# A change to a kernel

A Trainium2 kernel in raw Bass. Each change is traced through the code before it is run; then its result is given, and at the end why.

## The inputs

From the reference program:

~~~python
D_MODEL = 1024
BATCH = 1
SEQ = 256
DEPTH = 1
PLE_DIM = 256
EPS = 1e-6
GLA_HEADS = 4
GLA_DK = D_MODEL // 2 // GLA_HEADS
GLA_DV = D_MODEL // GLA_HEADS
GLA_RANK = 16
GLA_TAU = 16.0
GLA_CHUNK = 64
GLA_QK_W = GLA_HEADS * GLA_DK
GLA_V_W = GLA_HEADS * GLA_DV
ATT_GROUPS = ((128, 1), (512, 4), (2048, 16))
ATT_HEADS_PER_GROUP = 4
ATT_HEAD_DIM = 128
N_ATT_GROUPS = len(ATT_GROUPS)
N_ATT_HEADS = N_ATT_GROUPS * ATT_HEADS_PER_GROUP
ATT_W = ATT_HEADS_PER_GROUP * ATT_HEAD_DIM
ATT_BLOCK = 128
REL_BUCKETS = 32
REL_MAX_DIST = 2048
D_FF = 4 * D_MODEL
NEG_INF = -1e30
SPLIT_SIZES = (GLA_QK_W, GLA_QK_W, GLA_V_W, GLA_V_W, GLA_RANK,
               N_ATT_GROUPS * 3 * ATT_W, 2 * D_MODEL)
IN_COLS = sum(SPLIT_SIZES)
DEPTH_2 = 2
CHUNK = 64
N_MIXERS = 2
N_CONV_LAYERS = (DEPTH_2 + 1) // 2
N_MLA_LAYERS = DEPTH_2 // 2
D_FF_2 = 2816
FFN_RES_WEIGHT = 0.5
CONV_WIDTH = 31
N_HEADS = 8
QK_NOPE = 128
QK_ROPE = 64
V_HEAD = 128
Q_LORA = 512
KV_LORA = 256
Q_BLOCK = 128
def setup_inputs(seed=0):
    out = dict(first_inputs(seed))
    for name, value in second_inputs(seed + 1).items():
        if name != "x":
            out[name + "_2"] = value
    return out
def setup_inputs(seed=0):
    import zlib
    import numpy as np
    out = dict(_drawn_inputs(seed))
    spreads = {}
    factors = {'ln1': 3.483,
     'b_a': 3.555,
     'gla_gn': 7.559,
     'ln2': 3.054,
     'ln3': 54.508,
     'ffn_norm1_2': 5.117,
     'mix_norm_2': 4.343,
     'ffn_norm2_2': 5.973,
     'conv_norm_2': 4.15,
     'mla_q_norm_2': 8.0,
     'mla_kv_norm_2': 8.0,
     'final_norm_2': 8.084}
    for name, (base, spread) in spreads.items():
        noise = np.random.default_rng([zlib.crc32(name.encode()), seed]).standard_normal(out[name].shape)
        drawn = base * np.exp(spread * noise) if base else spread * noise
        out[name] = __import__('jax').numpy.asarray(drawn.astype(out[name].dtype))
    for name, factor in factors.items():
        out[name] = (out[name] * factor).astype(out[name].dtype)
    return out
~~~

## The kernel

This version passes the check below. Parts that the changes do not touch are left out, as marked.

~~~python
from contextlib import ExitStack
import numpy as np
import concourse.bass as bass
from concourse import mybir
F32 = mybir.dt.float32
F32R = mybir.dt.float32r
BF16 = mybir.dt.bfloat16
I32 = mybir.dt.int32
ACT = mybir.ActivationFunctionType
ALU = mybir.AluOpType
AX_X = mybir.AxisListType.X
P = 128
D = 1024
T = 256
NT = T // P
NC = D // P
EPS = 1e-6
W = 256
RING = 8
# ... lines 20 to 48 left out
COPIES_ACT, COPIES_DVE, COPIES_POOL = COPIES[0:5], COPIES[5:12], COPIES[12:16]
SILENT = ("conv", "ffn1_up0", )
ATT_AT = {2: (64, 68, 72), 0: (32, 36, 44), 1: (40, 48, 56)}
GLA_AT = {("gla_k", 1): "z", ("gla_v", 0): "log", ("gla_v", 1): "cum", ("gla_v", 2): "q'", ("gla_v", 3): "kdec",
          ("att_q2", 0): "scores", ("att_q2", 1): "upd0", ("att_k2", 0): "upd2", ("att_k2", 1): "o",
# ... lines 54 to 59 stand in the diff
def bias_table():
    out = np.zeros((REL_BUCKETS + 1, ATT_G, BIAS_N), np.float32)
    exact = REL_BUCKETS // 2
    for g, (win, dil) in enumerate(ATT_GROUPS):
        for j in range(BIAS_N):
# ... lines 65 to 84 left out
def lin(const, coeff, i):
    return const if i is None or coeff == 0 else i * coeff + const
class Phase:
    def __init__(self, name, src, groups, kns, moving, evac, layout="F", width=W, loop=None):
        self.name, self.src, self.groups, self.kns = name, src, groups, kns
        self.moving, self.evac, self.layout, self.width, self.loop = moving, evac, layout, width, loop
        self.k0 = [sum(kns[:j]) for j in range(len(kns))]
    def segments(self):
        if self.loop is None:
            yield list(range(self.groups)), None
# ... lines 95 to 98 left out
        yield list(range(first + per * turns, self.groups)), None
    def halves(self, g):
        return self.name in WIDE and (g < self.groups - 1 or self.evac[0] in ("keep", "keep_tok"))
    def block(self, g, j):
        return self.block0 + g * len(self.kns) + j
def program(nc, a, out):
    with ExitStack() as ctx:
        def sb(name, shape, dt=F32):
            return ctx.enter_context(nc.sbuf_tensor(name, shape, dt))
        def sem(name):
            return ctx.enter_context(nc.semaphore(name))
# ... lines 110 to 113 left out
        raw_guard = nc.sbuf_tensor("raw", [P, RING, 4, 2, W], F32)
        raw = raw_guard.__enter__()
        raw_guard.__exit__(None, None, None)
        wsplit = sb("wsplit", [P, RING, 4, 2, W], F32R)
# ... lines 118 to 134 left out
        rstd_tok = sb("rstd_tok", [P, NT])
# ... lines 136 to 162 left out
        ps = ctx.enter_context(nc.psum_tensor("ps", [P, 2, 2, 512], F32))
# ... lines 164 to 167 left out
        def unit(u):
            return units(u)[:, 0, :]
# ... lines 170 to 176 left out
        def cols(ap, at=0, width=W):
# ... lines 178 to 197 left out
        phases = []
# ... lines 199 to 221 left out
        for kind, g in (("pg", 0), ("pg", 1), ("pp", 0), ("pp", 1), ("pg", 2), ("pp", 2), ("pg", 3), ("pp", 3)):
            if kind == "pg":
                add(f"w_pg{g}", cols(a["w_pg"][0], g * W), 1, K8, from_xa, ("func", ACT.Sigmoid, 2 * g))
            else:
                add(f"w_pp{g}", cols(a["w_pp"][0], g * W), 1, [2], from_parts(16), ("ple", g))
        def ffn(w, i, nxt):
            add(f"{w}_up{i}", pair_cols(a[f"{w}_w1_2"][i], a[f"{w}_w3_2"][i]), 2 * FF2 // W, K8,
                from_parts(22) if (w, i) == ("ffn1", 0) else from_xa, ("swiglu",), loop=(2, 4, 4))
            if nxt is None:
# ... lines 231 to 249 left out
        add("ukv_nope", lora(ukv, 0, NOPE, NOPE + VH, 2), 4, [2], from_parts(8), ("keep", 32))
        add("ukv_v", lora(ukv, NOPE, VH, NOPE + VH, 2), 4, [2], from_parts(8), ("keep_tok", 40), layout="T")
        add("w_o", cols(a["mla_w_o_2"][0]), 4, K8, from_parts(0), ("resid", 1.0, gn["ffn_norm2_2"] + 8))
        ffn("ffn2", 1, None)
        by = {p.name: p for p in phases}
        blocks, nblk, ngrp, ngate, nkept, nlow = [], 0, 0, 0, 0, 0
        GATES = {"func": 1, "swiglu": 0.5, "glu": 0.5}
        for p in phases:
# ... lines 258 to 263 stand in the diff
            blocks += [(p, g, j) for g in range(p.groups) for j in range(len(p.kns))]
        moving, made = {}, 0
        for name, n in (("w_in", 8), ("ogla", 8), ("oatt", 4), ("mix", 8), ("mlp1", 8), ("mlp2", 32), ("w_pg", 8),
                        ("ple", 2), ("ffn1_up0", 8), ("ffn1_down0", 22), ("pw1", 8), ("conv", 8), ("ffn2_up0", 8),
                        ("ffn2_down0", 22), ("ffn1_up1", 8), ("ffn1_down1", 22), ("mla_a", 8), ("cq", 4),
# ... lines 269 to 271 left out
        source = {**{f"y_gla{g}": "ogla" for g in range(4)}, **{f"y_att{g}": "oatt" for g in range(4)}, "w_out": "mix", **{f"w_pp{g}": "ple" for g in range(4)}, **{f"w_pg{g}": "w_pg" for g in range(4)}, "pw2": "conv", "mla_kr": "mla_a",
                  "uq_nope": "cq", "uq_rope": "cq", "ukv_nope": "ckv", "ukv_v": "ckv", "w_o": "omla"}
        for p in phases:
            p.ready = moving[source.get(p.name, p.name if p.name in moving else "w_in")]
        after = {"w_out": "mlp1", "mlp2": "w_pg", "pw2": "ffn2_up0", "ffn1_down0": "pw1", "ffn2_down0": "ffn1_up1",
                 "ffn1_down1": "mla_a", "w_o": "ffn2_up1"}
# ... lines 278 to 292 left out
        conv_last = ps[:, 1 - by["pw1"].group0 % 2, 0, 0:T]
        def conv_out(i, c):
            return conv_last if (i, c) == (3, 1) else misc[:, i, c * T:(c + 1) * T]
        conv_ss = ps[:, by["pw1"].group0 % 2, 0, T:T + NT]
        conv_r = ps[:, 1 - by["pw1"].group0 % 2, 0, T:2 * T]
# ... lines 298 to 308 left out
        turned_q = [unit(48 + h) for h in range(MLA_H)]
        turned_k = [unit(56), unit(57)]
        MARK_ROWS = ((P // 2, 3 * P // 4), (0, P // 4))
        x_tok = flat(44, 8).rearrange("p (t n) -> p t n", t=NT)
        out_tok = flat(52, 8).rearrange("p (t n) -> p t n", t=NT)
        gain_row = flat(60, 4)
        xrow = flat(0, 8).rearrange("p (t n) -> p t n", t=NT)
# ... lines 316 to 347 left out
        copied_dve = sem("copied_dve")
        copied_pool = sem("copied_pool")
        conv_w_ready = sem("conv_w_ready")
        half_squared = sem("half_squared")
        conv_w_dve = sem("conv_w_dve")
# ... lines 353 to 358 stand in the diff
        ready = sem("ready")
        gate_in = sem("gate_in")
        gate_out = sem("gate_out")
        new_x = sem("new_x")
        squared = sem("squared")
        summed = sem("summed")
        norm_sum = sem("norm_sum")
# ... lines 366 to 372 stand in the diff
        turned = sem("turned")
        x_high = sem("x_high")
        x_copied = sem("x_copied")
        s_ha = sem("s_ha")
        s_ln1 = sem("s_ln1")
# ... lines 378 to 390 left out
        name_steps("pe", ["ln1T"] + [f"xT{c}" for c in range(4)]
                   + ["rstd", "gainT", "ha", "rel", "z", "cum", "scores", "koutT", "upd0", "upd1", "upd2", "o", "oT", "att0.qk0", "att0.qk"]
                   + [n for h in range(3) for n in (f"att{h}.pT", f"att{h}.pv", f"att{h + 1}.qk0", f"att{h + 1}.qk")]
                   + ["att3.pT", "att3.pv", "pT", "tapsT", "conv0", "conv1", "conv2", "conv3a", "conv3", "convr", "rope_k", "rope_q0", "rope_q1", "ckv.tokT"]
                   + heads(("qk", 0), ("pT", 2), ("pv", 3)) + ["ffn2_up1.tokT", "xtok0", "xtok1"])
        name_steps("dv", ["ln1", "ss", "diag", "ha_w", "gain", "ha", "rel", "z", "abs", "log", "b", "blast", "gla_in", "attn"]
# ... lines 397 to 399 left out
                   + ["rope_k", "rope_q0", "rope_q1"]
# ... lines 401 to 407 left out
        def dv_did(e, n):
            e.wait_ge(s_dv, order["dv"][n])
        def ac_did(e, n):
            e.wait_ge(s_ac, order["ac"][n])
        def locate(s):
            return blocks[s]
        block = ctx.enter_context(nc.Block())
        @block.sync
        def _(sp):
            for half, landed_x in ((0, s_x), (1, s_x2)):
                at = slice(half * D // 2, (half + 1) * D // 2)
                sp.dma_start(flat(0, 8).rearrange("p (t n) -> p t n", t=NT)[:, :, at],
                             a["x"][0].rearrange("(t p) n -> p t n", p=P)[:, :, at]).then_inc(landed_x, 16)
            def load(p, g, j, s0, i, per):
                if p.name == "w_o" and g == 3 and j == 0:
                    sp.wait_ge(used, by["uq_nope"].block0)
                    sp.dma_start(gain_row, a["final_norm_2"].partition_broadcast(P)).then_inc(s_gain_row, 16)
                if s0 >= RING:
                    sp.wait_ge(used, lin(s0 - RING + 1, RING, i))
                kn = p.kns[j]
                if p.evac[0] in ("swiglu", "glu"):
                    where = (lin(g // 2, per // 2, i), g % 2)
                else:
                    where = lin(g, per, i)
                pieces = p.src(where, p.k0[j], kn)
                for c, n, src in pieces:
                    sp.dma_start(raw[:, s0 % RING, 0:kn, 1, c:c + n], src).then_inc(raw_landed[s0 % RING], 16)
            for p in phases:
                for groups, turns in p.segments():
                    if turns is None:
                        for g in groups:
                            for j in range(len(p.kns)):
                                load(p, g, j, p.block(g, j), None, 0)
                    else:
                        with sp.Fori(0, turns) as i:
                            for g in groups:
                                for j in range(len(p.kns)):
                                    load(p, g, j, p.block(g, j), i, len(groups))
# ... lines 446 to 450 left out
        landed, tally = [], [0] * RING
        for s, (p, g, j) in enumerate(blocks):
            tally[s % RING] += 16 * len(p.src((0, 0) if p.evac[0] in ("swiglu", "glu") else 0, 0, 1))
            landed.append(tally[s % RING])
        @block.tensor
        def _(pe):
            mm = nc.tensor.matmul
            def product_group(p, g, i, per, first, part=None):
                bank = (p.group0 + g) % 2
                if p.group0 + g >= 2 and (part is None or 0 in part):
                    pe.wait_ge(val_done, lin(p.group0 + g - 1, per, i))
                nk = sum(p.kns)
                for j in range(len(p.kns)) if part is None else part:
                    kn = p.kns[j]
                    s = p.block(g, j)
                    slot = s % RING
                    F = p.layout == "F"
                    def operands(kk, c):
                        mov, w = p.moving(p.k0[j] + kk), wsplit[:, slot, kk, :, :]
# ... lines 470 to 473 left out
                    def high(kk, c, end):
                        mov, w, wh, _, mh, _ = operands(kk, c)
                        still, both = (wh, mov) if F else (mh, w)
                        return mm(ps[:, bank, c, :], still, both.rearrange("p h t -> p (h t)"),
                                  start=p.k0[j] + kk == 0, stop=end, skip_group_check=True)
                    def low(kk, c, end):
                        _, _, wh, wl, mh, ml = operands(kk, c)
                        still, moves = (wl, mh) if F else (ml, wh)
                        return mm(ps[:, bank, c, T:2 * T], still, moves, start=False, stop=end, skip_group_check=True)
# ... lines 483 to 488 stand in the diff
                    if rows and j % 2 == 0:
# ... lines 490 to 512 stand in the diff
                            st, en = k == 0, k == nk - 1
                            if p.halves(g):
                                high(kk, c, False)
                                last = low(kk, c, en)
# ... lines 517 to 519 left out
                            for n, (still, moves) in enumerate(terms):
                                last = mm(ps[:, bank, c, 0:T], still, moves, start=st and n == 0, stop=en and n == 2,
                                          skip_group_check=True)
                    last.then_inc(used, 1)
# ... lines 524 to 527 left out
            def conv_sum(early):
                q = pairs["conv"][0]
                if early:
                    pe.wait_ge(val_done, by["pw1"].group0 + 7)
                    pe.wait_ge(summed, q + 3)
                for c in range(1 if early else 2):
# ... lines 534 to 538 left out
                    for t in range(NT):
# ... lines 540 to 543 left out
            def idle_products(n):
                for _ in range(n):
                    mm(ps[:, by["pw1"].group0 % 2, 1, 0:T], ones[:, :], cos[:, :], start=True, stop=True,
                       skip_group_check=True)
            def conv_factors():
                dv_did(pe, "convdiag")
                for t in range(NT):
# ... lines 551 to 563 left out
            for _ in range(5):
                transpose_to(ps[:, 1, 1, 0:P], ident[:, :])
            pe.wait_ge(s_ln1, 16)
            transpose_to(ps[:, 0, 0, 0:NC], gain_rows[0:NC, :], NC).then_inc(s_pe, 1)
# ... lines 568 to 674 left out
            def attend(name, step, ng, qk, value, masked=False, par=0):
# ... lines 676 to 700 left out
                if step == "pv":
                    ac_did(pe, f"{name}.pT")
                    o = misc[:, 3, 0:T] if ng > 1 else ps[:, 1 - by["w_o"].group0 % 2, par % 2, 0:T]
# ... lines 704 to 706 left out
                    for g in range(ng):
                        for t in range(NT):
# ... lines 709 to 712 left out
            def att_head(h, step):
                if step == "qk":
                    if h == 0:
                        pe.wait_ge(kept, by["att_v1"].kept0 + 2)
                        dv_did(pe, "og")
                if step == "pv" and h:
                    dv_did(pe, f"att{h - 1}.o")
                attend(f"att{h}", step, ATT_G, lambda g: [(unit(ATT_AT[g][0] + h), unit(ATT_AT[g][1] + h))],
                       lambda g, t: unit(ATT_AT[g][2] + 2 * (h // 2) + t)[:, (h % 2) * P:(h % 2) * P + P])
# ... lines 722 to 736 left out
            def key_turn():
                pe.wait_ge(kept, by["mla_kr"].kept0 + 1)
                mm(misc[:, 2, 0:T], ropec[:, 1:1 + P], plain[:, 6, :], start=True, stop=True).then_inc(s_pe, 1)
            def query_turns():
                pe.wait_ge(kept, by["uq_rope"].kept0 + 2)
# ... lines 742 to 746 left out
            def mla_head(h, step):
                if step == "qk" and h in (0, 4):
                    pe.wait_ge(turned, 2 + h // 4)
                if step == "qk" and h >= 2:
# ... lines 751 to 757 stand in the diff
                       lambda g: [(plain[:, 20 + h, :], plain[:, 32 + h, :]),
                                  (turned_q[h], turned_k[h % 2])],
                       lambda g, t: plain[:, 40 + 2 * (h // 2) + t, (h % 2) * P:(h % 2) * P + P],
                       masked=True, par=h)
# ... lines 762 to 767 left out
            for p in phases:
                for groups, turns in p.segments():
                    if turns is not None:
                        with pe.Fori(0, turns) as i:
                            for g in groups:
                                product_group(p, g, i, len(groups), False)
                        continue
                    for g in groups:
                        if p.name == "ukv_v" and g < 3:
# ... lines 777 to 803 left out
                        if p.name == "mlp2" and g == 0:
                            pe.wait_ge(s_p, 16)
                            for k in range(2):
                                for t in range(NT):
                                    last = transpose_to(misc[:, 0, k * T + t * P:k * T + (t + 1) * P],
                                                        unit(64 + t)[:, k * P:(k + 1) * P])
# ... lines 810 to 837 left out
        def _(act):
            act_fn = nc.scalar.activation
# ... lines 840 to 845 left out
            def load_table(func):
                act_fn(idle[0:1, :], ident[0:1, 0:1], func)
# ... lines 848 to 850 left out
            def round_block(p, g, j, s0, i):
                slot, kn = s0 % RING, p.kns[j]
                act.wait_ge(raw_landed[slot], lin(landed[s0], 16, i))
                nc.scalar.copy(wsplit[:, slot, 0:kn, 0, 0:p.width], raw[:, slot, 0:kn, 1, 0:p.width]
                               ).then_inc(hi_done, 1)
# ... lines 856 to 871 left out
            def take_lohalf(p, g, i, per):
                G = p.group0 + g
                act.wait_ge(used, lin(p.block(g, len(p.kns) - 1) + 1, RING if i is not None else 0, i))
                if G >= 2:
                    act.wait_ge(val_done, lin(G - 1, per, i))
                nc.scalar.copy(lohalf[:, G % 2, :, :], ps[:, G % 2, :, T:2 * T]).then_inc(lohalf_done, 1)
            def square_pair(name, c, src):
# ... lines 879 to 885 left out
                if name == "ln_f":
                    for k in range(2):
                        last = act_fn(sq[:, q % 2, k, :], src[:, k, :], ACT.Square,
                                      scale=gain_sq[:, 2 * c + k:2 * c + k + 1])
                    last.then_inc(squared, 1)
                else:
                    act_fn(sq[:, q % 2, :, :], src, ACT.Square).then_inc(squared, 1)
            def norm_step(name, features=D):
# ... lines 894 to 897 left out
                last = act_fn(root[:, :], conv_ss if name == "conv" else misc[:, 3, 0:T], ACT.Sqrt, bias=consts[:, 2:3] if name == "ln_f" else consts[:, 0:1], scale=1.0 / features)
                last.then_inc(norm_root, 1)
            def evacuate(p, g, i, per):
                kind = p.evac[0]
                if p.halves(g):
                    take_lohalf(p, g, i, per)
                if kind == "func":
                    n = p.gate0 + g
                    act.wait_ge(gate_in, n + 1)
                    act_fn(units(p.evac[2] + 2 * g, 2), t1[:, :, :], p.evac[1]).then_inc(gate_out, 1)
                if kind in ("swiglu", "glu") and g % 2 == 0:
                    n = p.gate0 + g // 2
                    act.wait_ge(gate_in, lin(n + 1, per // 2, i))
                    act_fn(gated[:, :, :], t1[:, :, :], ACT.Silu if kind == "swiglu" else ACT.Sigmoid
                           ).then_inc(gate_out, 1)
                if kind in ("resid", "ple"):
                    c = p.evac[1] if kind == "ple" else g
                    if kind == "ple":
                        act.wait_ge(new_x, new_x_at["ln_f"] + c + 1)
                        for k in (2 * c, 2 * c + 1):
                            last = act_fn(parts[:, 22 + k, 0, :], x[:, k, :], ACT.Copy, scale=gain_both[:, k:k + 1])
                        last.then_inc(ple_high, 1)
                    square_pair(pair_of[p.name], c, x[:, 2 * c:2 * c + 2, :])
                if kind == "out":
                    for t in range(NT):
                        act.wait_ge(new_tok, 2 * g + t + 1)
                        act_fn(sq[:, g % 2, t, :], x_tok[:, t, g * W:(g + 1) * W], ACT.Square,
# ... lines 925 to 941 stand in the diff
                    step(act_fn(flat(28, 4), flat(28, 4), ACT.Exp, scale=-1.0))
                    nc.scalar.activation(flat(28, 4), flat(28, 4), ACT.Ln, bias=1.0).then_inc(s_ac, 1)
                    settle()
                if k == "cum":
                    dv_did(act, "b")
                    act_fn(flat(40, 4), flat(36, 4), ACT.Exp)
                    act_fn(flat(44, 4), flat(36, 4), ACT.Exp, scale=-1.0).then_inc(s_ac, 1)
                    settle()
                    dv_did(act, "blast")
                    act_fn(blast[:, :], blast[:, :], ACT.Exp)
                    act_fn(flat(48, 4), flat(48, 4), ACT.Exp).then_inc(s_ac, 1)
                    settle()
                if k == "scores":
                    pe_did(act, "koutT")
                    dv_did(act, "gla_in")
                    nc.scalar.copy(flat(40, 4), misc_flat[:, 1024:2048]).then_inc(s_ac, 1)
                    settle()
                if k == "o":
                    pe_did(act, "o")
                    for n in range(8):
                        last = act_fn(unit(n), misc_flat[:, n * GLA_DV:(n + 1) * GLA_DV], ACT.Square,
# ... lines 963 to 965 left out
                    act_fn(stat[:, 8:16], stat[:, 0:8], ACT.Sqrt, bias=consts[:, 0:1], scale=1.0 / GLA_DV
                           ).then_inc(s_ac, 1)
                    settle()
            def attend(name, ng, what, par=0):
                l0, l1, p0, p1, st = softmax_places(ng, par)
                if what == "exp":
                    dv_did(act, f"{name}.max")
                    o0, o1 = logit_banks(ng, par) if ng == 1 else (l0, l1)
                    act_fn(l0, o0, ACT.Exp, bias=st[:, 2:3], accum_out=st[:, 4:5])
                    act_fn(l1, o1, ACT.Exp, bias=st[:, 3:4], accum_out=st[:, 5:6]).then_inc(s_ac, 1)
# ... lines 976 to 984 left out
            load_table(ACT.Sqrt)
            dv_did(act, "ln1")
            for c in range(4):
                if c >= 2:
                    round_block(*locate(c - 2), c - 2, None)
                pe_did(act, f"xT{c}")
                for k in (2 * c, 2 * c + 1):
                    last = act_fn(xa[:, k, 0, :], misc[:, c, (k % 2) * T:(k % 2 + 1) * T], ACT.Copy,
                                  scale=gain[:, k:k + 1])
                last.then_inc(x_high, 1)
            round_block(*locate(2), 2, None)
# ... lines 996 to 1001 left out
            round_block(*locate(3), 3, None)
            copy_input(1)
            dv_did(act, "ss")
            act_fn(root_tok[:, :], half_tok[:, :], ACT.Sqrt, bias=consts[:, 0:1], scale=1.0 / D).then_inc(s_ac, 1)
            settle()
            round_block(*locate(4), 4, None)
            copy_input(2)
            copy_input(3)
            def angles():
                dv_did(act, "trig")
                act_fn(sin[:, :], gained[:, 0, :], ACT.Sin, scale=0.5)
# ... lines 1013 to 1018 stand in the diff
                            for g in groups:
                                for j in range(len(p.kns)):
                                    ahead(p, g, j, i)
                                evacuate(p, g, i, len(groups))
                        continue
                    for g in groups:
                        for j in range(len(p.kns)):
# ... lines 1026 to 1034 left out
                        if p.name == "w_pg0":
                            dv_did(act, "lnf_gain")
                            act_fn(gain_sq[:, :], gain_sq[:, :], ACT.Sqrt, bias=consts[:, 0:1]).then_inc(s_ac, 1)
                            settle()
                            load_table(ACT.Sigmoid)
                        if p.name == "ffn1_up0" and g == 18:
                            norm_step("ffn1_up0")
                        if p.name == "gates" and g % 2 == 1:
                            attend(f"att{g // 2}", ATT_G, "exp")
                        if p.name == "pw1" and g in (2, 4, 6):
# ... lines 1045 to 1054 stand in the diff
                            angles()
                        if p.name == "mla_a" and g == 2:
                            norm_step("cq", Q_LORA)
                        if p.name == "ukv_v" and g < 3:
                            attend(f"mla{g}", 1, "exp", g)
# ... lines 1060 to 1064 left out
                if p.name == "pw1":
# ... lines 1066 to 1069 left out
                    load_table(ACT.Sqrt)
                    pe_did(act, "conv3a")
                    act_fn(sq[:, q % 2, 0, :], conv_out(3, 0), ACT.Square).then_inc(half_squared, 1)
                    pe_did(act, "conv3")
                    act_fn(sq[:, q % 2, 1, :], conv_out(3, 1), ACT.Square).then_inc(squared, 1)
                    act.wait_ge(norm_sum, norms["conv"] + 1)
                    act_fn(root_tok[:, :], conv_ss, ACT.Sqrt, bias=consts[:, 0:1], scale=1.0 / D).then_inc(norm_root, 1)
                    for i in range(4):
                        for c in (2 * i, 2 * i + 1):
                            dv_did(act, "convn0a" if c == 0 else f"convn{i}")
                            at = GAIN_AT["conv_norm_2"] + c
                            last = act_fn(plain[:, c, :], plain[:, c, :], ACT.Silu, scale=gain[:, at:at + 1])
# ... lines 1082 to 1089 left out
                if p.name == "ukv_v":
# ... lines 1091 to 1094 left out
            dv_did(act, "outsum")
            act_fn(root_tok[:, :], half_tok[:, :], ACT.Sqrt, bias=consts[:, 0:1], scale=1.0 / D).then_inc(s_ac, 1)
            dv_did(act, "out")
            for h in range(2):
                part = out_tok[:, 1, h * D // 2:(h + 1) * D // 2]
                act_fn(part, part, ACT.Copy, scale=rstd_tok[:, 1:2]).then_inc(scaled_act, 1)
                act.wait_ge(scaled_act, h + 1)
                act.dma_start(out[0][P:T, h * D // 2:(h + 1) * D // 2], part).then_inc(s_out, 16)
        @block.vector
        def _(v):
# ... lines 1105 to 1109 left out
            def step(ins):
                mine[0] += 1
                ins.then_inc(dve, 1)
                v.wait_ge(dve, lin(mine[0], loop[1], loop[0]))
# ... lines 1114 to 1116 left out
            def keep(p, g, ins):
                ins.then_inc(kept, 1)
                v.wait_ge(kept, p.kept0 + g + 1)
            def rest_block(p, g, j, s0, i):
                slot, kn = s0 % RING, p.kns[j]
                v.wait_ge(hi_done, lin(s0 + 1, RING, i))
                TT(wsplit[:, slot, 0:kn, 1, 0:p.width], raw[:, slot, 0:kn, 1, 0:p.width],
                   wsplit[:, slot, 0:kn, 0, 0:p.width].bitcast(F32), ALU.subtract).then_inc(lo_done, 1)
# ... lines 1125 to 1131 stand in the diff
                    rest_block(p, o // len(p.kns), o % len(p.kns), s, i)
            def split_gained(dst, src, at, n, gain=gain):
                for c in range(n):
                    ins = TS(dst[:, c, 0, :], src[:, c, :], gain[:, at + c:at + c + 1], None, ALU.mult)
                step(ins)
                for c in range(n):
                    STT(dst[:, c, 1, :], src[:, c, :], gain[:, at + c:at + c + 1], dst[:, c, 0, :].bitcast(F32),
                        ALU.mult, ALU.subtract).then_inc(ready, 1)
                halves[0] += n
            def after_split():
                if halves[0]:
                    v.wait_ge(ready, lin(halves[0], halves[1], loop[0]))
            def split(dst, src, n):
                step(vec.tensor_copy(dst[:, :, 0, :], src))
                TT(dst[:, :, 1, :], src, dst[:, :, 0, :].bitcast(F32), ALU.subtract).then_inc(ready, n)
# ... lines 1147 to 1151 left out
            def evacuate(p, g, i, per):
                kind, nch, G = p.evac[0], p.width // P, p.group0 + g
                r2 = bcast(rstd[:, :], nch)
                total = ps[:, G % 2, 0:nch, 0:T]
                def taken():
                    if not p.halves(g):
                        v.sem_inc(val_done, 1)
                if p.halves(g):
                    v.wait_ge(lohalf_done, lin(p.low0 + g + 1, per, i))
                    after_split()
                    TT(val[:, :, :], total, lohalf[:, G % 2, :, :], ALU.add).then_inc(val_done, 1)
                    v.wait_ge(val_done, lin(G + 1, per, i))
                    total = val[:, :, :]
                else:
                    v.wait_ge(used, lin(p.block(g, len(p.kns) - 1) + 1, RING if i is not None else 0, i))
                    after_split()
                if kind == "keep":
                    r = rstd2 if p.name in ("ukv_nope",) else rstd
                    scale = p.evac[2] if len(p.evac) > 2 else 1.0
                    keep(p, g, STT(units(p.evac[1] + 2 * g, nch), total, scale, bcast(r[:, :], nch),
# ... lines 1172 to 1194 left out
                if kind in ("swiglu", "glu") and g % 2 == 0:
                    n = p.gate0 + g // 2
                    v.wait_ge(gate_out, lin(n, per // 2, i))
                    TT(t1[:, :, :], total, r2, ALU.mult).then_inc(gate_in, 1)
                    v.wait_ge(gate_in, lin(n + 1, per // 2, i))
                    taken()
                if kind in ("swiglu", "glu") and g % 2 == 1:
# ... lines 1202 to 1205 left out
                    v.wait_ge(gate_out, lin(n + 1, per // 2, i))
# ... lines 1207 to 1231 left out
                if kind == "times":
                    v.wait_ge(gate_out, by["gates"].gate0 + 8)
# ... lines 1234 to 1259 left out
                if kind == "resid":
                    xs = x[:, 2 * g:2 * g + 2, :]
                    if p.name == "mlp2" or "_down" in p.name:
# ... lines 1263 to 1266 left out
                        STT(xs, val[:, :, :], p.evac[1], xs, ALU.mult, ALU.add).then_inc(new_x, 1)
                        v.wait_ge(new_x, new_x_at[pair_of[p.name]] + g + 1)
                    else:
                        STT(xs, total, p.evac[1], xs, ALU.mult, ALU.add).then_inc(new_x, 1)
# ... lines 1271 to 1276 left out
                if kind == "ple":
                    c = p.evac[1]
                    v.wait_ge(gate_out, by[f"w_pg{c}"].gate0 + 1)
# ... lines 1280 to 1286 left out
            def ple_rest(c):
                v.wait_ge(ple_high, c + 1)
                for k in (2 * c, 2 * c + 1):
                    STT(parts[:, 22 + k, 1, :], x[:, k, :], gain_both[:, k:k + 1], parts[:, 22 + k, 0, :].bitcast(F32),
                        ALU.mult, ALU.subtract).then_inc(ready, 1)
                halves[0] += 2
            def conv_weights(c):
                if c == 0:
                    v.wait_ge(const_ready, 1)
                    v.wait_ge(used, by["ffn1_down0"].block0)
# ... lines 1297 to 1328 left out
            def gla_step(k):
# ... lines 1330 to 1380 left out
                if k in ("og0", "og1"):
                    if k == "og0":
                        v.wait_ge(gate_out, by["hr"].gate0 + 4)
# ... lines 1384 to 1426 left out
            def rope_queries(n):
                pe_did(v, f"rope_q{n}")
                v.wait_ge(turned, n + 1)
# ... lines 1430 to 1442 left out
            def low_input(c):
                v.wait_ge(x_high, c + 1)
                after_split()
                for k in (2 * c, 2 * c + 1):
                    STT(xa[:, k, 1, :], misc[:, c, (k % 2) * T:(k % 2 + 1) * T], gain[:, k:k + 1],
                        xa[:, k, 0, :].bitcast(F32), ALU.mult, ALU.subtract).then_inc(ready, 1)
# ... lines 1449 to 1488 left out
            for p in phases:
                if p.name == "pw1":
                    v.wait_ge(used, p.block0)
                for groups, turns in p.segments():
                    if turns is not None:
# ... lines 1494 to 1496 left out
                        with v.Fori(0, turns) as i:
                            loop[:] = [i, per_turn]
                            for g in groups:
                                for j in range(len(p.kns)):
                                    ahead(p, g, j, i)
                                evacuate(p, g, i, len(groups))
# ... lines 1503 to 1508 left out
                    for g in groups:
# ... lines 1510 to 1512 left out
                        for j in range(len(p.kns)):
                            if p.name in ("w_pg1", "w_pg2", "w_pg3") and j == 1 or p.evac[0] == "ple":
                                evacuate(p, g, None, 0)
# ... lines 1516 to 1518 left out
                            if (p.name, g, j) in PLE_REST:
                                ple_rest(PLE_REST.index((p.name, g, j)))
                            if p.name == "ffn1_down0" and (g, j) in TABLES_AT:
                                conv_weights(TABLES_AT.index((g, j)))
# ... lines 1523 to 1543 left out
                            if g == 7:
                                split(parts[:, 18:22, :, :], units(20, 4), 4)
                            attend(f"att{g // 2}", ATT_G, "norm")
                        if p.name == "ukv_v":
                            if g < 3:
# ... lines 1549 to 1555 stand in the diff
                            done("ple_in", vec.tensor_copy(units(66, 2), misc[:, 0, :].rearrange(
                                "p (k t) -> p k t", k=2)))
                        if p.name == "uq_rope" and g == 1:
                            norm_step("ckv", rstd2)
                            rope_keys()
# ... lines 1561 to 1570 left out
                        if (p.name, g) in TOKENS:
                            pe_did(v, f"{TOKENS[p.name, g]}.tokT")
                            step(vec.reciprocal(rstd_tok[:, :], misc[:, 3, T:T + NT]))
# ... lines 1574 to 1586 left out
                if p.name == "pw1":
                    v.wait_ge(norm_root, norms["conv"] + 1)
                    vec.reciprocal(rstd_tok[:, :], root_tok[:, :]).then_inc(norm_read, 1)
                    v.wait_ge(norm_read, norms["conv"] + 1)
                    for t in range(NT):
                        ins = TS(conv_diag[:, t, :], ident[:, :], rstd_tok[:, t:t + 1], None, ALU.mult)
# ... lines 1593 to 1595 left out
                    def scaled(i):
                        if i in (0, 3):
                            for c in range(2):
                                ins = TT(unit(2 * i + c), conv_out(i, c), rstd[:, :], ALU.mult)
# ... lines 1600 to 1608 left out
                    def rest_pair(i):
                        ac_did(v, f"convh{i}")
                        TT(parts[:, 16 + 2 * i:18 + 2 * i, 1, :], units(2 * i, 2),
                           parts[:, 16 + 2 * i:18 + 2 * i, 0, :].bitcast(F32), ALU.subtract).then_inc(ready, 2)
# ... lines 1613 to 1637 left out
            for h in range(2):
                part = out_tok[:, 0, h * D // 2:(h + 1) * D // 2]
                TS(part, part, rstd_tok[:, 0:1], None, ALU.mult).then_inc(scaled_dve, 1)
        @block.gpsimd
        def _(pl):
            gp = nc.gpsimd
            mine = [0]
            def step(ins):
                mine[0] += 1
                ins.then_inc(pool, 1)
                pl.wait_ge(pool, mine[0])
            step(gp.memset(ident[:, :], 0.0))
            step(gp.affine_select(out=ident[:, :], in_=ident[:, :], compare_op=ALU.not_equal, fill=1.0, base=0,
                                  pattern=[[-1, P]], channel_multiplier=1))
            pl.sem_inc(ident_ready, 1)
            step(gp.memset(relrow[REL_BUCKETS:REL_BUCKETS + 1, :], 1.0))
            step(gp.memset(consts[:, 0:1], EPS))
            step(gp.memset(consts[:, 1:2], TWO_PI / 4))
            step(gp.memset(consts[:, 2:3], EPS * EPS))
            step(gp.memset(ha, 1.0))
            step(gp.memset(wa2, 0.0))
            step(gp.memset(w_ha, 0.0))
            step(gp.memset(tri[:, :], 1.0 / 16.0))
            step(gp.affine_select(out=tri[:, :], in_=tri[:, :], compare_op=ALU.is_ge, fill=0.0, base=0,
                                  pattern=[[1, P]], channel_multiplier=-1))
            step(gp.memset(tri[0:GLA_CHUNK, GLA_CHUNK:P], 0.0))
            step(gp.memset(quad[:, :], 0.0))
            for q in range(4):
                step(gp.affine_select(out=quad[:, :], in_=quad[:, :], compare_op=ALU.not_equal, fill=1.0,
                                      base=-32 * q, pattern=[[-1, 32]], channel_multiplier=1))
            gp.memset(ones[:, :], 1.0).then_inc(const_ready, 1)
            def shift_copies(n):
                dv_did(pl, f"glu{n}")
                if n >= 2:
                    pe_did(pl, f"conv{n - 2}")
                for h, q in COPIES_POOL:
                    last = gp.tensor_copy(*shift_copy(n, h, q))
                last.then_inc(copied_pool, 1)
                pl.wait_ge(copied_pool, n + 1)
            def conv_weights(c):
                gp.tensor_tensor(conv_w(c), quad[:, :].unsqueeze(1).unsqueeze(1).to_broadcast([P, 8, 4, 32]),
                                 conv_taps(c), ALU.mult).then_inc(conv_w_ready, 1)
            def small_inputs():
                pl.wait_ge(used, 1)
                pl.dma_start(w_ha[:, :, 0:GLA_RANK], rows(w_in)[:, :, COL_HA:COL_HA + GLA_RANK]).then_inc(s_ha, 16)
                dv_did(pl, "ss")
                at = 0
                for name, n in GAINS:
                    v = a[name]
                    v = v if len(v.shape) == 1 else v.rearrange("a n -> (a n)")
                    if at:
                        pl.dma_start(gain_rows[at:at + n, :], v.rearrange("(c p) -> c p", p=P)).then_inc(s_rows, 16)
                    at += n
                for q in range(3):
                    pl.dma_start(wa2[32 * q:32 * q + GLA_RANK, :], a["w_a2"][0]).then_inc(s_setup, 16)
                pl.dma_start(wa2[96:97, :], a["b_a"]).then_inc(s_setup, 16)
                pl.dma_start(relrow[0:REL_BUCKETS, :], a["rel_bias"]).then_inc(s_setup, 16)
                pl.dma_start(onehot, a["bias_c"].rearrange("b g j -> b (g j)")).then_inc(s_setup, 16)
# ... lines 1696 to 1707 stand in the diff
                    for odd in range(2):
                        half = slice(odd * ROPE, (odd + 1) * ROPE)
# ... lines 1710 to 1715 stand in the diff
                    pl.dma_start(bias_dram.rearrange("g h j -> h g j"), relout.rearrange("h (g j) -> h g j", g=ATT_G)
                                 ).then_inc(s_rel, 16)
                    pl.wait_ge(s_rel, 16)
                    pe_did(pl, "z")
                    for h in range(ATT_H):
                        if h >= 2:
                            dv_did(pl, f"att{h - 2}.max")
                        src = bass.AP(bias_dram.tensor, h * BIAS_N,
                                      [[1, P], [ATT_H * BIAS_N, ATT_G], [1, T]])
                        pl.dma_start(sbias[:, h % 2, :, :], src).then_inc(s_bias[h % 2], 16)
                if name == "w_pg":
                    pe_did(pl, "att3.pv")
                    pl.dma_start(units(64, 2), a["p"][0, 0].rearrange("(t p) n -> p t n", p=P)).then_inc(s_p, 16)
                    step(gp.memset(dw_rows, 0.0))
                    dw = a["conv_w_dw_2"][0].rearrange("j (h g c) -> h g j c", h=2, c=32)
                    for h in range(2):
                        for m in range(8):
                            nt = min(4, CONV_W - 4 * m)
                            pl.dma_start(dw_rows[16 * m:16 * m + 16, h * P:h * P + 32 * nt].rearrange(
                                "g (j c) -> g j c", j=nt), dw[h, :, 4 * m:4 * m + nt, :]).then_inc(s_dw, 16)
                if name == "conv":
                    dv_did(pl, "taps")
                    pl.wait_ge(used, by["pw1"].block0)
                    for i in range(2):
                        gp.memset(shifted(i)[:, :, :, 0:CONV_W - 1], 0.0)
                        last = gp.memset(shifted(i)[:, :, :, SHIFTED - 3:SHIFTED], 0.0)
                    last.then_inc(pads_zero, 1)
                    pl.wait_ge(pads_zero, 1)
# ... lines 1744 to 1746 left out
                    pl.wait_ge(conv_w_ready, NC - 5)
                    shift_copies(1)
                if norms[name]:
                    pl.wait_ge(norm_sum, norms[name])
                if name == "mla_a":
                    step(gp.memset(units(48, MLA_H + 2), 0.0))
                    for odd, marks in enumerate(MARK_ROWS):
                        for t, r in enumerate(marks):
                            step(gp.memset(plain[r:r + 1, 48 + odd:48 + MLA_H:2, t * P:t * P + MLA_CHUNK], 1.0))
                            step(gp.memset(plain[r:r + 1, 56 + odd, t * P + MLA_CHUNK:(t + 1) * P], NEG))
# ... lines 1757 to 1760 left out
                for c in range(n):
                    q = q0 + c
                    pl.wait_ge(squared, q + 1)
                    if name == "conv" and c == 3:
                        pl.wait_ge(norm_sum, norms[name] + 1)
                        pl.sem_inc(summed, 1)
# ... lines 1767 to 1769 left out
                    else:
                        pl.wait_ge(summed, q)
                        step(gp.tensor_tensor(acc[:, 1, :], sq[:, q % 2, 0, :], sq[:, q % 2, 1, :], ALU.add))
                        gp.tensor_tensor(acc[:, 0, :], acc[:, 0, :], acc[:, 1, :], ALU.add).then_inc(summed, 1)
                    if name == "conv" and c < 2:
                        pl.wait_ge(summed, q + 1)
# ... lines 1776 to 1804 left out
~~~

## The check

Each version is built for the chip and then run in the instruction-level simulator with its race detector on. The run must end, and the outputs must be finite and agree with the reference within bounds. A version can fail by a data race, a semaphore race, a deadlock, NaN or inf, wrong values, a read of memory that it has not written, or a refusal by the build. The simulator fills memory that was never written with NaN and refuses most reads of bytes that still belong to an earlier tile.

## Change 1, to the kernel above

~~~diff
--- before.py
+++ after.py
@@ -54,6 +54,7 @@
           ("att_v2", 0): "on0", ("hr", 0): "on1", ("hr", 1): "oT", ("att_q0", 0): "og0", ("att_q0", 1): "og1"}
 WIDE = (["gla_q", "gla_k", "gla_v", "hr", "w_out", "mlp1", "mlp2", "pw2", "w_o"] + [f"att_{w}{g}" for w in "qkv" for g in range(3)]
         + [f"ffn{n}_{w}{i}" for n in (1, 2) for w in ("up", "down") for i in range(2)])
+POOL_REST = ("ukv_nope", "ukv_v")
 TOKENS = {("uq_nope", 1): "ckv", ("ffn2_up1", 1): "ffn2_up1"}
 TABLES_AT = [(0, 2), (0, 4), (0, 6), (1, 3), (1, 5)]
 PLE_REST = [("w_pp1", 0, 0), ("w_pg2", 0, 0), ("w_pg3", 0, 0)]
@@ -258,6 +259,7 @@
             p.block0, p.group0, p.gate0, p.kept0, p.low0 = nblk, ngrp, ngate, nkept, nlow
             nlow += sum(p.halves(g) for g in range(p.groups))
             nkept += p.groups if p.evac[0] in ("keep", "keep_tok") else 0
+            p.by_pool = sum(q.groups * len(q.kns) for q in phases[:phases.index(p)] if q.name in POOL_REST)
             nblk += p.groups * len(p.kns)
             ngrp += p.groups
             ngate += int(p.groups * GATES.get(p.evac[0], 0))
@@ -353,6 +355,7 @@
         raw_landed = [sem(f"raw_landed{i}") for i in range(RING)]
         hi_done = sem("hi_done")
         lo_done = sem("lo_done")
+        lo_pool = sem("lo_pool")
         used = sem("used")
         lohalf_done = sem("lohalf_done")
         val_done = sem("val_done")
@@ -366,7 +369,6 @@
         norm_root = sem("norm_root")
         norm_read = sem("norm_read")
         kept = sem("kept")
-        values_kept = sem("values_kept")
         const_ready = sem("const_ready")
         ple_high = sem("ple_high")
         ident_ready = sem("ident_ready")
@@ -483,6 +485,11 @@
                     places = [(kk, c) for kk in range(kn) for c in range(p.width // P)]
                     ends = j == len(p.kns) - 1
                     rows = p.halves(g) and not (first and (ends or p.name == "pw2"))
+                    def low_there():
+                        if p.name in POOL_REST:
+                            pe.wait_ge(lo_pool, p.by_pool + g + 1)
+                        else:
+                            pe.wait_ge(lo_done, lin(s - p.by_pool + 1, RING if i is not None else 0, i))
                     def input_there(kk, c):
                         if first and c == 0:
                             pe.wait_ge(ready, p.ready + p.k0[j] + kk + 1)
@@ -490,23 +497,23 @@
                         if F:
                             pe.wait_ge(hi_done, lin(s + 1, RING if i is not None else 0, i))
                         else:
-                            pe.wait_ge(lo_done, lin(s + 1, RING if i is not None else 0, i))
+                            low_there()
                         for kk, c in places:
                             input_there(kk, c)
                             high(kk, c, False)
                         if F:
-                            pe.wait_ge(lo_done, lin(s + 1, RING if i is not None else 0, i))
+                            low_there()
                         for kk, c in places:
                             last = low(kk, c, ends and kk == kn - 1)
                     elif rows:
-                        pe.wait_ge(lo_done, lin(s + 1, RING if i is not None else 0, i))
+                        low_there()
                         for kk, c in places:
                             input_there(kk, c)
                             low(kk, c, False)
                         for kk, c in places:
                             last = high(kk, c, ends and kk == kn - 1)
                     else:
-                        pe.wait_ge(lo_done, lin(s + 1, RING if i is not None else 0, i))
+                        low_there()
                         for kk, c in places:
                             k = p.k0[j] + kk
                             input_there(kk, c)
@@ -751,7 +758,7 @@
                     ac_did(pe, f"mla{h - 2}.exp")
                 if step == "pv":
                     if h < 2:
-                        pe.wait_ge(values_kept, 4)
+                        pe.wait_ge(kept, by["ukv_v"].kept0 + 4)
                     else:
                         pe.wait_ge(ready, by["w_o"].ready + h - 1)
                 attend(f"mla{h}", step, 1,
@@ -925,17 +932,6 @@
                                accum_out=sum_tok[:, t, g:g + 1]).then_inc(squared_tok, 1)
                 if kind == "keep_sq":
                     square_pair("cq" if g < 2 else "ckv", g % 2, units(2 * g, 2))
-            def keep_values(p, g):
-                G = p.group0 + g
-                act.wait_ge(used, p.block(g, len(p.kns) - 1) + 1)
-                dv_did(act, "rope_q1")
-                for t in range(NT):
-                    last = act_fn(unit(p.evac[1] + 2 * g + t), ps[:, G % 2, t, 0:T], ACT.Copy,
-                                  scale=rstd_tok[:, t:t + 1])
-                last.then_inc(values_kept, 1)
-                act.wait_ge(values_kept, g + 1)
-                act.wait_ge(val_done, G)
-                act.sem_inc(val_done, 1)
             def gla_step(k):
                 if k == "z":
                     dv_did(act, "abs")
@@ -1013,6 +1009,8 @@
                 act_fn(cos[:, :], gained[:, 1, :], ACT.Sin, scale=-0.5, bias=consts[:, 1:2]).then_inc(s_ac, 1)
                 settle()
             for p in phases:
+                if p.name == "ukv_nope":
+                    load_table(ACT.Exp)
                 for groups, turns in p.segments():
                     if turns is not None:
                         with act.Fori(0, turns) as i:
@@ -1045,10 +1043,7 @@
                             shift_copies(g // 2 - 1)
                         if p.evac[0] == "out" and g == 3:
                             load_table(ACT.Sqrt)
-                        if p.name == "ukv_v":
-                            keep_values(p, g)
-                        else:
-                            evacuate(p, g, None, 0)
+                        evacuate(p, g, None, 0)
                         if (p.name, g) in GLA_AT:
                             gla_step(GLA_AT[p.name, g])
                         if p.name == "att_v2" and g == 0:
@@ -1125,7 +1120,7 @@
             def ahead(p, g, j, i):
                 s = p.block(g, j) + REST_AHEAD
                 if i is None:
-                    if s < len(blocks):
+                    if s < len(blocks) and locate(s)[0].name not in POOL_REST:
                         rest_block(*locate(s), s, None)
                 else:
                     o = g * len(p.kns) + j + REST_AHEAD
@@ -1549,7 +1544,7 @@
                                 attend(f"mla{g}", 1, "max", par=g)
                             if 1 <= g < 3:
                                 attend(f"mla{g - 1}", 1, "norm", par=g - 1)
-                        if p.name not in ("w_pg1", "w_pg2", "w_pg3", "ukv_v") and p.evac[0] != "ple":
+                        if p.name not in ("w_pg1", "w_pg2", "w_pg3") and p.evac[0] != "ple":
                             evacuate(p, g, None, 0)
                         if p.name == "mlp2" and g == 0:
                             pe_did(v, "pT")
@@ -1696,12 +1691,19 @@
                 pl.dma_start(ropec[:, :], a["rope_c"]).then_inc(s_setup, 16)
                 pl.dma_start(posi, a["positions_2"][0].partition_broadcast(P)).then_inc(s_setup, 16)
             small_inputs()
+            def pool_rest(p, g):
+                slot, kn = p.block(g, 0) % RING, p.kns[0]
+                pl.wait_ge(hi_done, p.block(g, 0) + 1)
+                gp.tensor_tensor(wsplit[:, slot, 0:kn, 1, :], raw[:, slot, 0:kn, 1, :],
+                                 wsplit[:, slot, 0:kn, 0, :].bitcast(F32), ALU.subtract).then_inc(lo_pool, 1)
             def turn_adds():
                 dv_did(pl, "rope_k")
                 for odd in range(2):
                     half = slice(odd * ROPE, (odd + 1) * ROPE)
                     last = gp.tensor_tensor(turned_k[odd][half, :], plain[half, 6, :], t1[half, 0, :], ALU.add)
                 last.then_inc(turned, 1)
+                for g in range(4):
+                    pool_rest(by["ukv_nope"], g)
                 for n in range(2):
                     dv_did(pl, f"rope_q{n}")
                     q = units(28 + 2 * n, 2)
@@ -1710,6 +1712,8 @@
                         first = 48 + 4 * n + odd
                         last = gp.tensor_tensor(plain[half, first:first + 3:2, :], q[half, :, :], t1[half, :, :], ALU.add)
                     last.then_inc(turned, 1)
+                    for g in (0,) if n == 0 else (1, 2, 3):
+                        pool_rest(by["ukv_v"], g)
             for name, (q0, n) in pairs.items():
                 if name == "mlp1":
                     dv_did(pl, "rel")
~~~

### Trace

1. The hunks, in order.
- `POOL_REST = ("ukv_nope", "ukv_v")`: new constant.
- `p.by_pool`: number of POOL_REST blocks in the phases before `p`.
- New semaphore `lo_pool`; `values_kept` removed.
- PE `low_there()`: waits `lo_pool >= by_pool + g + 1` in POOL_REST phases, else `lo_done >= s - by_pool + 1`; it replaces four `lo_done` waits.
- PE `mla_head` "pv", h < 2: waits `kept >= by["ukv_v"].kept0 + 4`.
- ACT `keep_values` removed, ACT `evacuate` runs for ukv_v; `load_table(ACT.Exp)` added before ukv_nope, writing `idle`.
- DVE `ahead` skips `rest_block` for POOL_REST blocks; DVE `evacuate` now runs for ukv_v (units 40 to 47, `ps` bank `G % 2`, `kept`, `val_done`).
- GpSimd `pool_rest` writes `wsplit[:, slot, 0:kn, 1, :]`, increments `lo_pool`; eight calls inside `turn_adds`.

2. Counts. Let N be `by["ukv_nope"].block0`. Both phases have 4 groups and `kns = [2]`, so ukv_nope holds blocks N to N+3, ukv_v N+4 to N+7, w_o starts at N+8. `by_pool` is 0 for ukv_nope, 4 for ukv_v, 8 from w_o on. PE waits `lo_pool` 1..4, then 5..8. GpSimd issues nope 0..3, v0, then v1..3: the k-th increment is the k-th block. DVE increments `lo_done` N times up to block N-1, skips eight, so block N+8 gives N+1, and PE waits `(N+8) - 8 + 1 = N+1`. In the ffn2_up1 loop `by_pool` stays 8 and the step per turn stays `RING`. The first rest blocks inside and after the loop are never POOL_REST blocks, since the loop branch keeps to its own phase. The counts agree.

3. Operand legality of `pool_rest`. `raw` and `wsplit` are SBUF, so the ban on GpSimd in PSUM does not apply. Shapes: `[128, 2, 256]` for all three, with `W = 256` the default width of both phases. The output is F32R on GpSimd. The Trainium skill does not say whether GpSimd may write that dtype. Whether `conv_w(c)` or `turned_k`, also GpSimd outputs feeding matmuls, are F32R is in left-out lines. This stays an open build risk.

4. Reads of `pool_rest`: who wrote them? `raw` slot by DMA, seen by ACT through `act.wait_ge(raw_landed[slot], ...)`; the high half by ACT's `nc.scalar.copy(...).then_inc(hi_done, 1)`. `pl.wait_ge(hi_done, p.block(g, 0) + 1)` follows both. Overwrite of the previous low half, block s-8: the load of s waited `used >= s - RING + 1`, and that chain reaches GpSimd through `raw_landed` and `hi_done`. `raw` and `wsplit` may alias by the released `raw_guard`; the write then covers the bytes read, element for element in one instruction.

5. Does the next DMA into the slot overtake GpSimd's read? Block N+8 loads after `used >= N+1`; PE's last matmul of block N comes after `low_there()`, i.e. `lo_pool >= 1`. Neither ukv phase is in `WIDE`, so `halves` is false and the `else` branch with `low_there()` first is taken. Ordered by that wait.

6. Neighbours on GpSimd. Consecutive `pool_rest` calls touch different slots; the turn adds touch `plain`, `t1` and `units`. No bytes are shared. Two `lo_pool` increments come from consecutive instructions of one engine, each on completion of all cores; a wait for 1 met by the second instruction would need it to finish first, and each core takes its share in order.

7. Deadlock through `rope_k`? DVE runs `norm_step("ckv", rstd2)` and `rope_keys()` at uq_rope g == 1. GpSimd then waits `hi_done >= N+1..N+4`. ACT's rounding of block N+3 needs `raw_landed`, so `used >= N-4`, a uq_nope or uq_rope block; these wait on `lo_done`, still DVE's. ACT's own place ahead is then inside the uq phases, whose evacuations there need no GpSimd turn. No cycle from these lines.

8. Deadlock through `rope_q0` and `rope_q1`? PE's ukv_v g0 needs `lo_pool >= 5`, after `dv_did(pl, "rope_q0")`; g1 needs 6, after `rope_q1`. `rope_queries(n)` waits `pe_did(v, f"rope_q{n}")` and `turned >= n + 1`. `turned >= 1` comes before the nope rests; `turned >= 2` comes after them and needs `hi_done >= N+4`, reachable by step 7. The call sites of `rope_queries` and `query_turns` are left out. The removed `keep_values` held `dv_did(act, "rope_q1")` at g = 0 with `val_done` behind it. Had DVE's `rope_q1` stood after DVE's place of ukv_v g1 it would matter: the new `evacuate` g1 waits `used >= N+6`, needing `lo_pool >= 6`. `mla_head` "qk" at h = 0 waits `turned >= 2`, and DVE's "max" of mla0 at g = 0 depends on it, so `rope_q0` precedes ukv_v g0 on DVE. The place of `rope_q1` is not printed.

9. GpSimd wait `hi_done >= N+8` for v3. Its load needs `used >= N`, the last uq_nope block. If ACT rounds block N+7 only after `attend("mla0", "exp")`, that needs qk0 and `turned >= 2`, both earlier than the v1..3 rests. A rounding after "mla1" exp needs PE's qk1 and DVE's evacuate g0, which need `lo_pool >= 5` only, if qk1 precedes group 1; that order is left out.

10. Waits that leave with `keep_values`: `used`, replaced by `v.wait_ge(used, ...)` in DVE `evacuate`; `val_done`, now counted by DVE's `taken()`; `values_kept`, replaced by `kept`, where `nkept` already counts "keep_tok" groups, so `kept0 + 4` is the fourth ukv_v keep. `dv_did(act, "rope_q1")` guarded units 40 to 47 or `rstd_tok`; on DVE `rstd_tok` is written by `step(vec.reciprocal(...))` at uq_nope g1, with a wait. The "keep_tok" branch of DVE `evacuate` is left out; `halves` names it and `att_v` uses `kept`, so the branch is live for those phases. Its factor for ukv_v cannot be read.

11. Deadlock on `kept0 + 4`? DVE reaches evacuate g3 after "norm" of mla0 and mla1 (g = 1, 2), which precede "pT" and "pv". With `heads(("qk", 0), ("pT", 2), ("pv", 3))`, pv0 comes late, and the old wait already needed PE's group 3 done first. DVE's evacuate g3 needs only `used >= N+8`. No cycle.

12. PSUM. ukv_v groups use `ps` bank `G % 2`; pv writes `ps[:, 1 - by["w_o"].group0 % 2, ...]`, the bank of ukv_v g3, and `kept >= kept0 + 4` fires on completion of that read. `load_table(ACT.Exp)` reads `ident[0:1, 0:1]`, long written, and writes `idle` after ACT's own waits in `settle()` that follow the last such write.

13. Weighing. No printed line gives a fault. Open: the F32R output on GpSimd, the place of `rope_q1`, the unseen "keep_tok" branch. The riskiest new access is GpSimd's write of the `wsplit` low half; `pl.wait_ge(hi_done, p.block(g, 0) + 1)` closes it in front and `pe.wait_ge(lo_pool, p.by_pool + g + 1)` behind. The version is expected to pass.

Verdict before the run: it passes the check (chance of passing: 70 in 100).

### Result

The version failed with a data race.

~~~text
RaceCondition: Serialization hazard (Pool instruction with Q7 core 0 reading SBUF partitions 64-79 then Pool instruction with Q7 core 4 reading SBUF partitions 64-79): the earlier instruction is Pool instruction #105 and engine Pool is only synchronized with Pool instructions through #103 when the current instruction issues; two Q7 cores both reading, or both writing, the same 16 SBUF partitions at the same time can corrupt data and hang the Pool engine (seen on trn2 hardware). Make the Pool engine wait for the earlier instruction's completion before it issues the current one.
Earlier instruction:
I-15593 :  PL TensorTensor out=[dt.float32@plain_set+1063168:[[16384, 64], [1, 256]]] in=[dt.float32@plain_set+1050112:[[16384, 64], [1, 256]], dt.float32@t1_set+32768:[[512, 64], [1, 256]]] op=AluOpType.add  update:S[turned]++1
Current instruction:
I-15595 :  PL TensorTensor wait:S[hi_done]>=439 out=[dt.float32r@wsplit_set+12544:[[16384, 128], [512, 2], [1, 256]]] in=[dt.float32@raw_set+12544:[[16384, 128], [512, 2], [1, 256]], dt.float32@wsplit_set+12288:[[16384, 128], [512, 2], [1, 256]]] op=AluOpType.subtract  update:S[lo_pool]++1
~~~

## Trying a fix

Pool instruction #105 is the `odd == 1` add under "rope_k": 64 partitions from 64, so core 0 reads 64-79. The current instruction is the first `pool_rest`, for ukv_nope group 0: 128 partitions from 0, so core 4 reads 64-79. `for g in range(4):` with `pool_rest`, put straight after `last.then_inc(turned, 1)`, set it off; `hi_done>=439` orders ACT, not Pool, which is synchronized through #103 only. The same slip follows each query add. Mirrored, it stands where `pool_rest` precedes an `odd == 1` add: cores 4-7 may still be on partitions that cores 0-3 take. Pool must wait for its own completion at each change. `turned` reaches 1, then `n + 2`; `lo_pool` reaches `p.by_pool + g + 1`. A wait inside `pool_rest` covers both mirrored places and whatever follows `turn_adds`.

~~~diff
--- before.py
+++ after.py
@@ -1697,4 +1697,5 @@
                 gp.tensor_tensor(wsplit[:, slot, 0:kn, 1, :], raw[:, slot, 0:kn, 1, :],
                                  wsplit[:, slot, 0:kn, 0, :].bitcast(F32), ALU.subtract).then_inc(lo_pool, 1)
+                pl.wait_ge(lo_pool, p.by_pool + g + 1)
             def turn_adds():
                 dv_did(pl, "rope_k")
@@ -1703,4 +1704,5 @@
                     last = gp.tensor_tensor(turned_k[odd][half, :], plain[half, 6, :], t1[half, 0, :], ALU.add)
                 last.then_inc(turned, 1)
+                pl.wait_ge(turned, 1)
                 for g in range(4):
                     pool_rest(by["ukv_nope"], g)
@@ -1713,4 +1715,5 @@
                         last = gp.tensor_tensor(plain[half, first:first + 3:2, :], q[half, :, :], t1[half, :, :], ALU.add)
                     last.then_inc(turned, 1)
+                    pl.wait_ge(turned, n + 2)
                     for g in (0,) if n == 0 else (1, 2, 3):
                         pool_rest(by["ukv_v"], g)
~~~

Each change between 64-partition adds and 128-partition subtractions now has a completion wait. The targets 1, 2, 3 for `turned` and 1 to 8 for `lo_pool` match Pool's own issued increments, so the waits need no other engine and add no deadlock. They also order successive increments. What remains is a second fault behind this one: the left-out "keep_tok" branch, or the place of `rope_q1` on DVE. Passing is more likely than not. Chance of passing: 74 in 100.

The patched version passed the check.

The run confirms that the waits close the reported pair and expose no second fault; the patched version was not run on a chip. The first `turned` wait closes the reported pair, and the later two close the same pair after the query adds. Neither kind of wait was run apart. The `lo_pool` wait is needed where an `odd == 1` add follows. Between consecutive `pool_rest` calls, which share a start partition, it adds more order than needed. The change is kept whole.

## Why change 1 failed

In two unsynchronized Pool instructions, different Q7 cores may not both read, or both write, the same 16 partitions, even when the tensors differ. That rule comes from the message, which reports corruption and hangs on trn2. The Trainium skill, "GPSIMD Engine Reference", adds that consecutive Pool instructions are no barrier between cores. Before the change no subtraction stood after the adds, so these lines needed no such wait.

The trace in hindsight. Step 6 visited the pair and closed it wrongly: "the turn adds touch `plain`, `t1` and `units`. No bytes are shared." It took shared bytes as the only hazard between Pool instructions. Its other sentence, "each core takes its share in order", was said of consecutive `pool_rest` calls, which all start at partition 0; it does not carry over to an add that starts at partition 64. The printed code showed the mismatch: `half = slice(odd * ROPE, (odd + 1) * ROPE)` against the full range of `pool_rest`, with no Pool wait on `turned` between them. Elsewhere Pool waits on itself, as in `step` and `pl.wait_ge(copied_pool, n + 1)`.

Step 13's "No printed line gives a fault" was false for the same reason. The two waits it weighed order GpSimd against ACT and PE, not against GpSimd. The build risk of step 3 did not arrive: the failing version was built with a float32r output on Pool, and the patched version keeps it. The counts of step 2 hold, and the patched version keeps them.

To carry over. When a GpSimd instruction is added, compare its start partitions, as well as its bytes, with those of the GpSimd instructions around it. Where different cores would both read, or both write, the same 16 partitions, as with a slice from partition 64 and a 128-partition instruction in either order, look for a wait that makes Pool issue the later one only after the earlier one has completed.
